# A change to a kernel

A Trainium2 kernel in Tile for eight cores. Each change is traced through the code before it is run; then its result is given, and at the end why.

## The inputs

From the reference program:

~~~python
D_MODEL = 1024
BATCH = 1
SEQ = 512
DEPTH = 1
N_HEADS = 8
HEAD_DIM = 64
N_KV_GROUPS = 2
HEADS_PER_GROUP = N_HEADS // N_KV_GROUPS
ATTN_WIDTH = N_HEADS * HEAD_DIM
KV_WIDTH = N_KV_GROUPS * HEAD_DIM
CMP_BLOCK = 32
CMP_STRIDE = 16
CMP_HIDDEN = 128
SEL_BLOCK = 64
SEL_TOP = 16
WINDOW = 512
Q_CHUNK = 64
FORCE_BONUS = 1.0e4
NEG_INF = -1.0e30
CONV_CH = 512
CONV_WIDTH = 31
FFN_DIM = 2816
FFN_CONV_WIDTH = 3
NORM_EPS = 1e-6
IN_SIZES = (ATTN_WIDTH, KV_WIDTH, KV_WIDTH, KV_WIDTH, KV_WIDTH, KV_WIDTH, KV_WIDTH,
            3 * N_HEADS, 2 * CONV_CH, 2 * D_MODEL)
N_IN = sum(IN_SIZES)
kernel_name = "hybrid_nsa_conformer_convffn"
_drawn_inputs = setup_float32
def setup_float32(seed: int = 0) -> dict:
    key = jax.random.key(0)
    keys = jax.random.split(key, 32)
    counter = [0]
    f32 = jnp.float32
    def nxt():
        k = keys[counter[0]]
        counter[0] += 1
        return k
    def dense(shape, fan_in):
        return jax.random.normal(nxt(), shape, f32) * fan_in ** -0.5
    def gain(shape):
        return 1.0 + 0.05 * jax.random.normal(nxt(), shape, f32)
    def small(shape, scale=0.02):
        return scale * jax.random.normal(nxt(), shape, f32)
    L = DEPTH
    return {
        "x": jax.random.normal(nxt(), (BATCH, SEQ, D_MODEL), f32),
        "norm1_g": gain((L, D_MODEL)),
        "w_in": dense((L, D_MODEL, N_IN), D_MODEL),
        "cmp_pe_k": small((L, CMP_BLOCK, HEAD_DIM), 0.1),
        "cmp_pe_v": small((L, CMP_BLOCK, HEAD_DIM), 0.1),
        "cmp_k_w1": dense((L, CMP_BLOCK * HEAD_DIM, CMP_HIDDEN), CMP_BLOCK * HEAD_DIM),
        "cmp_k_w2": dense((L, CMP_HIDDEN, HEAD_DIM), CMP_HIDDEN),
        "cmp_v_w1": dense((L, CMP_BLOCK * HEAD_DIM, CMP_HIDDEN), CMP_BLOCK * HEAD_DIM),
        "cmp_v_w2": dense((L, CMP_HIDDEN, HEAD_DIM), CMP_HIDDEN),
        "w_attn_br": dense((L, ATTN_WIDTH, D_MODEL), ATTN_WIDTH),
        "conv_dw_w": dense((L, CONV_WIDTH, CONV_CH), CONV_WIDTH),
        "conv_dw_b": small((L, CONV_CH)),
        "conv_ln_g": gain((L, CONV_CH)),
        "conv_ln_b": small((L, CONV_CH)),
        "w_conv_br": dense((L, CONV_CH, D_MODEL), CONV_CH),
        "w_out": dense((L, D_MODEL, D_MODEL), D_MODEL),
        "norm2_g": gain((L, D_MODEL)),
        "ffn_w_up": dense((L, D_MODEL, 2 * FFN_DIM), D_MODEL),
        "ffn_dw_w": dense((L, FFN_CONV_WIDTH, 2 * FFN_DIM), FFN_CONV_WIDTH),
        "ffn_dw_b": small((L, 2 * FFN_DIM)),
        "ffn_w_down": dense((L, FFN_DIM, D_MODEL), FFN_DIM),
        "final_g": gain((D_MODEL,)),
    }
def setup_float32(seed=0):
    import zlib
    import numpy as np
    out = dict(_drawn_inputs(seed))
    spreads = {}
    factors = {'cmp_pe_k': 42.055,
     'cmp_pe_v': 3.037,
     'conv_dw_b': 3.883,
     'conv_ln_g': 2.867,
     'conv_ln_b': 8.0,
     'ffn_dw_b': 4.175,
     'cmp_k_w1': 2.701}
    for name, (base, spread) in spreads.items():
        noise = np.random.default_rng([zlib.crc32(name.encode()), seed]).standard_normal(out[name].shape)
        drawn = base * np.exp(spread * noise) if base else spread * noise
        out[name] = __import__('jax').numpy.asarray(drawn.astype(out[name].dtype))
    for name, factor in factors.items():
        out[name] = (out[name] * factor).astype(out[name].dtype)
    return out
def setup_inputs():
    return {k: jnp.asarray(v).astype(jnp.bfloat16) for k, v in setup_float32(0).items()}
~~~

## The kernel

This version passes the check below. Parts that the changes do not touch are left out, as marked.

~~~python
import numpy as np
import concourse.bass as bass
from concourse import mybir
from concourse.libnrt import PhysicalAddress
from concourse.masks import make_identity
from concourse.replica_groups import get_dma_mask_from_physical, logical_to_physical_core_id
BF = mybir.dt.bfloat16
F32 = mybir.dt.float32
ACT = mybir.ActivationFunctionType
ALU = mybir.AluOpType
AX = mybir.AxisListType
GROUPS = [list(range(8))]
EPS = 1e-6
NEG = -1.0e30
def input_shard_spec():
    return {}
def kernel(tc, ins, outs):
    nc = tc.nc
    V, S, P, T = nc.vector, nc.scalar, nc.gpsimd, nc.tensor
    pid = nc.sync.partition_id()
    pidv = nc.vector.partition_id()
    pidt = nc.tensor.partition_id()
# ... lines 23 to 28 left out
    SYNC = mybir.DependencyInfo(mybir.DependencyClass.Sync, mybir.DependencyReason.DATA)
    with tc.sbuf_pool(name="c", bufs=1) as cp, tc.sbuf_pool(name="wk", bufs=3) as wk, \
         tc.psum_pool(name="ps", bufs=1) as pp:
        def own_t(t, p):
            return t.rearrange("p (n l) -> p n l", l=16)[:, bass.ds((p % 4) // 2, 31), bass.ds((p % 2) * 8, 8)]
        def mm_ps(shape, name, tag="mm", bufs=4):
            return pp.tile(shape, F32, name=name, tag=tag, bufs=bufs)
        def tr_ps(shape, name, dt=BF):
            return pp.tile(shape, dt, name=name, tag="tr", bufs=2)
        def sb(shape, name, dt=BF):
            return cp.tile(shape, dt, name=name)
        def w2k(shape, name, dt=F32):
            return wk.tile(shape, dt, name=name, tag="w2k", bufs=8)
        def ld(out, in_, after=None):
            i = nc.sync.dma_start(out=out, in_=in_)
            if after is not None:
                tc.add_manual_dep(i.ins, after.ins.name, SYNC, reason="keep the DMA queue short")
            return i
        chain = []
        def ldc(out, in_, after=None):
            i = ld(out, in_, after)
            if len(chain) >= 3:
                tc.add_manual_dep(i.ins, chain[-3].ins.name, SYNC, reason="keep the DMA queue short")
            chain.append(i)
            return i
        zT = sb([128, 8, 64], "zT")
        oR = sb([128, 8, 64], "oR")
        gR = [sb([128, 8, 64], f"gR{i}") for i in range(2)]
        hidR = sb([128, 8, 62], "hidR", F32)
        PC = [range(0, 2), range(2, 4), range(4, 8)]
        h2T = [sb([128, len(p), 8, 64], f"h2T{i}") for i, p in enumerate(PC)]
        r2B = sb([128, 8, 64], "r2B", F32)
        PD = [range(0, 6), range(6, 8)]
        dnR = [[sb([128, 8, len(p), 32], f"dnR{h}{i}") for i, p in enumerate(PD)] for h in range(2)]
        w_ot = sb([128, 8, 1024], "w_ot")
        with tc.collective(replica_groups=GROUPS,
                           shared_outs=[zT[0:64], oR[0:64], gR[0][:], gR[1][:], hidR[:], r2B[:]] + [h[:] for h in h2T] + [d[:] for dh in dnR for d in dh] + [w_ot[:]],
                           sems=19) as cc, tc.manual_schedule():
            sem = list(cc.sems)
            def xchg(dst, src, **kw):
                s = sem.pop(0)
                inc = cc.remote_dma_broadcast_einops(dst, src, remote_sem=s, **kw)
                cc.wait_inc(s, inc, acquire=[dst])
            xr = [wk.tile([128, 1024], BF, name=f"xr{i}", tag="xr", bufs=4) for i in range(4)]
# ... lines 73 to 105 left out
            for u in range(2):
                ld(w_b[:, :, u, :], w_in[:, :, bass.ds(grp * 64 + (512 + 128 * u), 64)])
            for i, nm in enumerate(["k", "v"]):
                ld(pe8[:, 64 * i:64 * i + 64], ins[f"cmp_pe_{nm}"][0][bass.ds(lq * 8, 8), :])
            for u in range(2):
                ld(w_cv[:, :, u, :], w_in[:, :, bass.ds(pid * 64 + (1304 + 512 * u), 64)])
            for i, nm in enumerate(["k", "v"]):
                ld(w1[64 * i:64 * i + 64, :, :], ins[f"cmp_{nm}_w1"][0][bass.ds(lq * 512, 512), :].rearrange("(l d) h -> d l h", d=64))
            w_rows = lambda nm: ins[nm][0].rearrange("(k p) n -> p k n", p=128)
            def ld_rows(t, nm, i, after=None):
                ldc(t[:, i:i + 1, :], w_rows(nm)[:, i:i + 1, :], after)
            def ld_up(i, after=None):
                for av in range(2):
                    ldc(w_up[:, 2 * i:2 * i + 2, av, :], w_rows("ffn_w_up")[:, 2 * i:2 * i + 2, bass.ds(pid * 352 + 2816 * av, 352)], after)
# ... lines 120 to 136 left out
            V.memset(wz[:], 0.0)
            ident = sb([128, 128], "ident")
            make_identity(nc, ident[:])
            nhalf = sb([128, 4], "nhalf", F32)
            P.memset(nhalf[:], -0.5)
            ones32 = sb([128, 128], "ones32", F32)
            V.memset(ones32[:], 1.0)
            ones = sb([128, 128], "ones")
# ... lines 145 to 153 left out
            po = pp.tile([64, 512], F32, name="ps_o", tag="acc", bufs=1)
# ... lines 155 to 163 left out
            qd = sb([128, 512], "qd")
# ... lines 165 to 169 left out
            r1B = sb([128, 512], "r1B", F32)
            psr = pp.tile([128, 512], F32, name="ps_r", tag="u", bufs=1)
            def warm(n):
                for _ in range(n):
                    T.matmul(po[:], lhsT=wz[:, 0:64], rhs=wz[:], start=False, stop=False)
            def xtile(i):
                ps = tr_ps([128, 6, 128], "ps_xt")
                ps2 = pp.tile([128, 2, 128], BF, name="ps_xt2", tag="mm", bufs=4)
                for k in range(8):
                    T.transpose(ps[:, k, :] if k < 6 else ps2[:, k - 6, :], xr[i][:, 128 * k:128 * k + 128], ident[:])
                V.tensor_tensor(hT[:, 0:6, 128 * i:128 * i + 128], ps[:], g1T[:, 0:6].unsqueeze(2).broadcast_to([128, 6, 128]), ALU.mult)
                for k in range(6, 8):
                    S.activation(hT[:, k, 128 * i:128 * i + 128], ps2[:, k - 6, :], ACT.Copy, scale=g1T[:, k:k + 1])
            def xsq(i):
                junk = w2k([128, 1024], "junk", BF)
                ss = sb([128, 1], f"ss{i}", F32)
                S.activation(junk[:], xr[i][:], ACT.Square, accum_out=ss[:])
                m = sb([128, 1], f"m1{i}", F32)
                P.tensor_scalar(m[:], ss[:], 1.0 / 1024, EPS, ALU.mult, ALU.add)
                P.tensor_tensor(r1[:, i:i + 1], m[:], nhalf[:, 0:1], ALU.pow)
                d = sb([128, 128], f"d1{i}", F32)
                P.tensor_scalar(d[:], ident[:], r1[:, i:i + 1], None, ALU.mult)
                return d
            def xbcast(i, d):
                T.matmul(psr[:, 128 * i:128 * i + 128], lhsT=ones32[:], rhs=d[:], start=True, stop=True)
            def proj(w, sl, tag="mm", bufs=4, ps=None, ks=range(8)):
                n = sl.stop - sl.start
                if ps is None:
                    ps = mm_ps([128, n], "ps_p", tag, bufs)
                for k in ks:
                    T.matmul(ps[:], lhsT=w(k), rhs=hT[:, k, sl], start=(k == 0), stop=(k == 7))
                return ps
            def pv(h):
                ps = mm_ps([128, 2, 131], "ps_v")
                for kt in range(2):
                    for k in range(8):
                        T.matmul(ps[:, kt, :], lhsT=hT[:, k, 256 * h + 128 * kt:256 * h + 128 * kt + 128], rhs=w_v[:, k, :], start=(k == 0), stop=(k == 7))
                return ps
            def pve(h, ps):
                for kt in range(2):
                    i = 2 * h + kt
                    S.activation(gt[:, i, :], ps[:, kt, 128:131], ACT.Tanh, scale=r1h[:, i:i + 1])
                for kt in range(2):
                    i = 2 * h + kt
                    S.activation(vR[:, i, :], ps[:, kt, 0:128], ACT.Copy, scale=r1[:, i:i + 1])
# ... lines 215 to 218 left out
            H = [slice(0, 256), slice(256, 512)]
            FULL = slice(0, 512)
# ... lines 221 to 223 left out
            def attn_s(i):
                n = 128 * (i + 1)
                pss = []
                for b in range(2):
                    ps = mm_ps([128, 512], "ps_s")
                    T.matmul(ps[:, 0:n], lhsT=qd[64 * b:64 * b + 64, 128 * i:128 * i + 128], rhs=ksw[64 * b:64 * b + 64, 0:n], start=True, stop=True)
                    pss.append(ps)
                return pss
            def attn_x(i, pss, bs=(0, 1)):
                n = 128 * (i + 1)
                for b in bs:
                    sneg = w2k([128, 512], "sneg")
                    nmx = wk.tile([128, 1], F32, name="nmx", bufs=8)
                    V.tensor_tensor_reduce(out=sneg[:, 0:n], in0=pss[b][:, 0:n], in1=master[:, 512 - n:512], scale=-1.0, scalar=3.0e38,
                                           op0=ALU.add, op1=ALU.min, accum_out=nmx[:])
                    pr = wk.tile([128, 512], BF, name="pr", bufs=8)
                    S.activation(pr[:, 0:n], sneg[:, 0:n], ACT.Exp, bias=nmx[:], scale=-1.0, accum_out=den[:, i, b:b + 1])
                    prs[i, b] = pr
            def attn_a(i):
                attn_x(i, attn_s(i))
            def co_a(i, n):
                V.reciprocal(co[:, i:i + n, :], den[:, i:i + n, :])
            def co_b(i, n):
                V.scalar_tensor_tensor(co[:, i:i + n, :], gt[:, i:i + n, 1:3], 1.0, co[:, i:i + n, :], ALU.add, ALU.mult)
            def attn_q(i, b):
                n = 128 * (i + 1)
                pq = wk.tile([128, 512], BF, name="pq", bufs=6)
                V.tensor_scalar(pq[:, 0:n], prs[i, b][:, 0:n], co[:, i, b:b + 1], None, ALU.mult)
                return pq
            def attn_t(i, pqs):
                prT = []
                for b in range(2):
                    pst = tr_ps([128, 4, 128], "ps_pt")
                    for kt in range(i + 1):
                        T.transpose(pst[:, kt, :], pqs[b][:, 128 * kt:128 * kt + 128], ident[:])
                    t = wk.tile([128, 4, 128], BF, name="prT", bufs=8)
                    if b == 0:
                        V.tensor_copy(t[:, 0:i + 1, :], pst[:, 0:i + 1, :])
                    else:
                        S.activation(t[:, 0:i + 1, :], pst[:, 0:i + 1, :], ACT.Copy)
                    prT.append(t)
                return prT
            def attn_c(i, prT):
                for b in range(2):
                    for kt in range(i + 1):
                        T.matmul(po[:, 128 * i:128 * i + 128], lhsT=vR[:, kt, 64 * b:64 * b + 64], rhs=prT[b][:, kt, :], start=False, stop=False)
# ... lines 270 to 275 left out
            d2 = xsq(2)
            psc0 = proj(lc, H[0])
            V.tensor_copy(w_q[:, :, 1, :], w_q[:, :, 0, :])
            xtile(3)
            V.tensor_scalar(master[:], dist[:], slope[:], None, ALU.mult)
            P.affine_select(master[:], master[:], pattern=[[-1, 512]], base=384, channel_multiplier=1, compare_op=ALU.is_ge, fill=NEG)
            xbcast(0, d0)
            xbcast(1, d1)
            S.activation(r1B[:, 0:256], psr[:, 0:256], ACT.Copy)
            d3 = xsq(3)
            V.tensor_tensor(ksw[:, H[0]], psc0[:], r1B[:, H[0]], ALU.mult)
            psq0 = proj(lqq, H[0])
            V.scalar_tensor_tensor(qd[:, H[0]], psq0[:], 0.125, r1B[:, H[0]], ALU.mult, ALU.mult)
            P.tensor_scalar(r1h[:], r1[:], 0.5, None, ALU.mult)
            P.tensor_copy(cw[:, 64:128], cw[:, 0:64])
            psc1 = proj(lc, H[1])
            distc = sb([128, 4, 31], "distc", F32)
            P.iota(distc[:], [[-128, 4], [16, 31]], base=31, channel_multiplier=-1, allow_small_or_imprecise_dtypes=True)
            mskc = sb([128, 4, 31], "mskc", F32)
            P.tensor_scalar(mskc[:], distc[:], 0.0, NEG, ALU.is_gt, ALU.mult)
            vrow = sb([128, 4], "vrow", F32)
            P.tensor_scalar(vrow[:], distc[:, :, 0], 0.0, None, ALU.is_le)
            biasc = sb([128, 4, 31], "biasc", F32)
            P.tensor_scalar(biasc[:], distc[:], slope[:], None, ALU.mult)
            P.tensor_tensor(biasc[:], biasc[:], mskc[:], ALU.add)
            pss0 = attn_s(0)
            attn_x(0, pss0)
            psq1 = proj(lqq, H[1])
            xbcast(2, d2)
            xbcast(3, d3)
            S.activation(r1B[:, 256:512], psr[:, 256:512], ACT.Copy)
            V.tensor_tensor(ksw[:, H[1]], psc1[:], r1B[:, H[1]], ALU.mult)
            pct = tr_ps([128, 40], "ps_cw")
            T.transpose(pct[:, 0:32], cw[:], ident[0:32, 0:32])
            T.transpose(pct[:, 32:40], pe8[:], ident[0:8, 0:8])
            cwT = sb([128, 32], "cwT", F32)
            attn_a(1)
            V.tensor_copy(cwT[:], pct[:, 0:32])
            id2 = sb([128, 64], "id2")
            for hh in range(2):
                P.tensor_scalar(id2[64 * hh:64 * hh + 64, :], ident[64 * hh:64 * hh + 64, 64 * hh:64 * hh + 64], 0.5, None, ALU.mult)
            for hh in range(2):
                n = 16 - hh
                P.tensor_tensor(dg[64 * hh:64 * hh + 64, 0:n, :], id2[64 * hh:64 * hh + 64, :].unsqueeze(1).broadcast_to([64, n, 64]),
                                cwT[64 * hh:64 * hh + 64, hh:31:2].unsqueeze(2).broadcast_to([64, n, 64]), ALU.mult)
            V.scalar_tensor_tensor(qd[:, H[1]], psq1[:], 0.125, r1B[:, H[1]], ALU.mult, ALU.mult)
            peT = sb([128, 8], "peT", F32)
            S.activation(peT[:], pct[:, 32:40], ACT.Copy)
            psb = tr_ps([128, 31, 8], "ps_b", F32)
            for k in range(8):
                T.matmul(psb[:], lhsT=lb(k), rhs=own_t(hT[:, k, :], pidt), start=(k == 0), stop=(k == 7))
            blk0 = sb([128, 8, 31], "blk0", F32)
            blk = sb([128, 8, 31], "blk")
            V.tensor_tensor(blk0[:], psb[:].rearrange("p n l -> p l n"), own_t(r1B[:], pidv).rearrange("p n l -> p l n"), ALU.mult)
            V.tensor_tensor(blk[:], blk0[:], peT[:].unsqueeze(2).broadcast_to([128, 8, 31]), ALU.add)
            attn_a(2)
            pscv = proj(lcv, FULL, "u", 1)
            psh = [tr_ps([128, 31], "ps_h", F32) for i in range(2)]
            for l in range(8):
# ... lines 335 to 344 left out
            ag = w2k([128, 512], "ag")
            V.tensor_tensor(ag[:], pscv[:], r1B[:], ALU.mult)
            thc = w2k([64, 512], "thc")
            S.activation(thc[:], ag[64:128, :], ACT.Tanh, scale=0.5)
            pv0 = pv(0)
            pve(0, pv0)
            pss3 = attn_s(3)
            pv1 = pv(1)
            V.scalar_tensor_tensor(z2[0:64, 30:542], thc[:], 1.0, ag[0:64, :], ALU.add, ALU.mult)
            attn_x(3, pss3, (0,))
            V.tensor_copy(z2[64:128, 29:541], z2[0:64, 30:542])
            co_a(0, 2)
            hid = sb([128, 62], "hid", F32)
            V.tensor_reduce(hid[:], hidR[:, bass.ds((pidv // 4) * 4, 4), :].rearrange("p r n -> p n r"), AX.X, ALU.add)
            co_b(0, 2)
            t1 = sb([128, 62], "t1", F32)
            S.activation(t1[:], hid[:], ACT.Square, scale=0.044715 ** 0.5)
            q0 = [attn_q(0, 0)]
            V.scalar_tensor_tensor(t1[:], t1[:], 1.0, hid[:], ALU.add, ALU.mult)
            S.activation(t1[:], t1[:], ACT.Tanh, scale=0.7978845608028654)
            q0.append(attn_q(0, 1))
            q1 = [attn_q(1, b) for b in range(2)]
            pve(1, pv1)
            ge = sb([128, 2, 31], "ge")
            V.scalar_tensor_tensor(ge[:].rearrange("p i n -> p (i n)"), t1[:], 1.0, hid[:], ALU.add, ALU.mult)
            psd = pp.tile([128, 256], F32, name="ps_dw", tag="u", bufs=1)
            def dwconv(taps):
                for i in taps:
                    for h in range(2):
                        T.matmul(psd[64 * h:64 * h + 64, :], lhsT=dg[:, i, :], rhs=z2[:, 256 * h + 2 * i:256 * h + 2 * i + 256], start=(i == 0), stop=(i == 15))
            dwconv(range(0, 8))
            prT0 = attn_t(0, q0)
            dwconv(range(8, 12))
            psm = mm_ps([128, 512], "ps_sm")
            pkc, pvc = psm[0:64, 0:31], psm[0:31, 32:96]
            pssc = psm[:, 96:220].rearrange("p (i n) -> p i n", n=31)
            pmu, pvar, prs_ = psm[:, 256:320], psm[0:64, 320:321], psm[:, 384:448]
            T.matmul(pkc, lhsT=w2[:, 0, :], rhs=ge[:, 0, :], start=True, stop=True)
            T.matmul(pvc, lhsT=ge[:, 1, :], rhs=w2[:, 1, :], start=True, stop=True)
            kcT = sb([64, 31], "kcT")
            V.tensor_scalar(kcT[:], pkc, 0.5, None, ALU.mult)
            vc = sb([31, 64], "vc")
            S.activation(vc[:], pvc, ACT.Copy, scale=0.5)
            psv = tr_ps([128, 24], "ps_vec")
            T.transpose(psv[:], vec[:], ident[0:24, 0:24])
            vecT = sb([128, 24], "vecT", F32)
            S.activation(vecT[:], psv[:], ACT.Copy)
            dwconv(range(12, 16))
            zO = sb([64, 512], "zO")
# ... lines 394 to 396 left out
            for i in range(4):
                T.matmul(pssc[:, i, :], lhsT=qd[0:64, 128 * i:128 * i + 128], rhs=kcT[:], start=True, stop=True)
            sc = sb([128, 4, 31], "sc", F32)
            V.tensor_tensor(sc[:], pssc, biasc[:], ALU.add)
            attn_x(3, pss3, (1,))
            mc = sb([128, 4], "mc", F32)
            V.tensor_reduce(mc[:], sc[:], AX.X, ALU.max)
            co_a(2, 1)
            V.tensor_tensor(sc[:], sc[:], mc[:].unsqueeze(2).broadcast_to([128, 4, 31]), ALU.subtract)
            co_b(2, 1)
            pc = sb([128, 4, 31], "pc")
# ... lines 408 to 410 left out
            lg0 = lambda k: w_gm[:, k, 0:128]
            lg1 = lambda k: w_gm[:, k, 128:256]
            psg0 = mm_ps([128, 512], "ps_g0")
            proj(lg0, FULL, ps=psg0, ks=range(0, 7))
            denc = sb([128, 4], "denc", F32)
            V.tensor_reduce(denc[:], pc[:], AX.X, ALU.add)
            zev = V.tensor_copy(zT[64:128, 0:8:2, :], zT[0:64, 1:8:2, :])
            for i in range(3, 8):
# ... lines 419 to 423 left out
            gtv = sb([128, 4], "gtv", F32)
            V.scalar_tensor_tensor(gtv[:], gt[:, :, 0], 1.0, vrow[:], ALU.add, ALU.mult)
            co_a(3, 1)
            V.tensor_tensor(coc[:], gtv[:], coc[:], ALU.mult)
            co_b(3, 1)
            prT2 = attn_t(2, q2)
            for i in range(4):
                T.matmul(pmu, lhsT=ones[:], rhs=zT[:, 2 * i, :], start=(i == 0), stop=(i == 3))
            pcs = sb([128, 4, 31], "pcs")
            V.tensor_tensor(pcs[:], pc[:], coc[:].unsqueeze(2).broadcast_to([128, 4, 31]), ALU.mult)
            zc = sb([128, 4, 64], "zc", F32)
            V.scalar_tensor_tensor(zc[:], pmu.unsqueeze(1).broadcast_to([128, 4, 64]), -1.0 / 512, zz, ALU.mult, ALU.add)
            zq = sb([128, 4, 64], "zq")
            S.activation(zq[:], zc[:], ACT.Square)
            q3 = [attn_q(3, b) for b in range(2)]
            lnT = sb([128, 8], "lnT", F32)
            V.tensor_scalar(lnT[:], vecT[:, 16:24], 0.5, None, ALU.mult)
            g2T, gfT = vecT[:, 0:8], vecT[:, 8:16]
            attn_c(0, prT0)
            attn_c(1, prT1)
            proj(lg0, FULL, ps=psg0, ks=range(7, 8))
            psct = tr_ps([31, 4, 128], "ps_ct")
            for i in range(4):
                T.transpose(psct[:, i, :], pcs[:, i, :], ident[:])
            psxt = tr_ps([128, 8, 64], "ps_xt2")
            for k in range(8):
                T.transpose(psxt[:, k, :], x_own[:, 128 * k:128 * k + 128], ident[0:64, 0:64])
            x2T = sb([128, 8, 64], "x2T")
            S.activation(x2T[:], psxt[:], ACT.Copy, scale=2.0)
            for i in range(4):
                T.matmul(pvar, lhsT=zq[:, i, :], rhs=ones[:, 0:1], start=(i == 0), stop=(i == 3))
            psg1 = mm_ps([128, 512], "ps_g1")
            proj(lg1, FULL, ps=psg1, ks=range(0, 3))
            rv = sb([64, 1], "rv", F32)
            V.tensor_scalar(rv[:], pvar, 1.0 / 512, EPS, ALU.mult, ALU.add)
            rvr = sb([64, 1], "rvr", F32)
            P.tensor_tensor(rvr[:], rv[:], nhalf[0:64, 0:1], ALU.pow)
            dln = sb([64, 64], "dln", F32)
            P.tensor_scalar(dln[:], ident[0:64, 0:64], rvr[:], None, ALU.mult)
            pcT = sb([31, 512], "pcT")
            V.tensor_copy(pcT[:], psct[:].rearrange("p i q -> p (i q)"))
            gO = sb([128, 2, 512], "gO")
            gtmp = [w2k([128, 512], f"gtmp{j}") for j in range(2)]
            prT3 = attn_t(3, q3)
            V.tensor_tensor(gtmp[0][:], psg0[:], r1B[:], ALU.mult)
            S.activation(gO[:, 0, :], gtmp[0][:], ACT.Tanh, scale=0.5)
            xchg(gR[0][:], gO[:, 0, :], rearrange="R p (S f) -> S p R f")
            proj(lg1, FULL, ps=psg1, ks=range(3, 4))
            V.tensor_tensor(zc[:], zc[:], lnT[:, 0:4].unsqueeze(2).broadcast_to([128, 4, 64]), ALU.mult)
            attn_c(2, prT2)
            T.matmul(prs_, lhsT=ones32[0:64, :], rhs=dln[:], start=True, stop=True)
            V.tensor_tensor(zc[:], zc[:], prs_.unsqueeze(1).broadcast_to([128, 4, 64]), ALU.mult)
            proj(lg1, FULL, ps=psg1, ks=range(4, 8))
            attn_c(3, prT3)
            T.matmul(po[:], lhsT=vc[:], rhs=pcT[:], start=False, stop=True)
            V.tensor_tensor(zc[:], zc[:], lnT[:, 4:8].unsqueeze(2).broadcast_to([128, 4, 64]), ALU.add)
            tz = sb([128, 4, 64], "tz", F32)
            S.activation(tz[:], zc[:], ACT.Tanh)
            V.tensor_tensor(gtmp[1][:], psg1[:], r1B[:], ALU.mult)
            oS = sb([64, 512], "oS")
            oev = S.activation(oS[:], po[:], ACT.Copy, scale=0.5)
            xchg(oR[0:64], oS[:], rearrange="R p (S f) -> S p R f")
            S.activation(gO[:, 1, :], gtmp[1][:], ACT.Tanh, scale=0.5)
            xchg(gR[1][:], gO[:, 1, :], rearrange="R p (S f) -> S p R f")
            ld_up(1, oev)
            ld_up(2, oev)
            ld_up(3, oev)
            zs = sb([128, 4, 64], "zs")
            V.scalar_tensor_tensor(zs[:], tz[:], 1.0, zc[:], ALU.add, ALU.mult)
            psyc = pp.tile([128, 8, 64], F32, name="ps_yc", tag="u", bufs=1)
            for n in range(8):
                for i in range(4):
                    T.matmul(psyc[:, n, :], lhsT=w_cb[:, i, 128 * n:128 * n + 128], rhs=zs[:, i, :], start=(i == 0), stop=(i == 3))
            V.tensor_copy(oR[64:128, 0:8:2, :], oR[0:64, 1:8:2, :])
            w_u4 = sb([128, 8, 2, 64], "w_u4")
            w_u5 = sb([128, 8, 2, 32], "w_u5")
            psya = [mm_ps([128, 4, 64], f"ps_ya{i}") for i in range(2)]
            mT = sb([128, 8, 64], "mT")
            ma = w2k([128, 8, 64], "ma")
            mb = w2k([128, 8, 64], "mb")
            V.scalar_tensor_tensor(mb[:], gR[0][:], 1.0, psyc[:], ALU.add, ALU.mult)
            psx = [mm_ps([128, 2, 64], "ps_x10"), mm_ps([128, 2, 64], "ps_x11"), pp.tile([128, 4, 64], F32, name="ps_x12", tag="acc", bufs=1)]
            for hf in range(2):
                sl = slice(4 * hf, 4 * hf + 4)
                for n in range(4 * hf, 4 * hf + 4):
                    for i in range(4):
                        T.matmul(psya[hf][:, n % 4, :], lhsT=w_at[:, i, 128 * n:128 * n + 128], rhs=oR[:, 2 * i, :], start=(i == 0), stop=(i == 3))
                if hf == 1:
                    for p, ns in zip(psx, PC):
                        T.matmul(p[:].rearrange("p n f -> p (n f)"), lhsT=ident[:], rhs=x2T[:, ns.start:ns.stop, :].rearrange("p n f -> p (n f)"), start=True, stop=False)
                V.scalar_tensor_tensor(ma[:, sl, :], gR[1][:, sl, :], 1.0, psya[hf][:], ALU.add, ALU.mult)
                V.tensor_tensor(mT[:, sl, :], ma[:, sl, :], mb[:, sl, :], ALU.add)
            psfw = tr_ps([128, 3, 8], "ps_fw")
            for i in range(3):
                m = 128 if i < 2 else 96
                T.transpose(psfw[0:m, i, :], fw[:, 128 * i:128 * i + m], ident[0:8, 0:8])
            fwT = sb([128, 2, 8], "fwT", F32)
            S.activation(fwT[:], psfw[:, 0:2, :], ACT.Copy)
# ... lines 522 to 526 left out
            dummy = sb([1, 4], "dummy", F32)
            S.activation(dummy[:], nhalf[0:1, :], ACT.Silu)
            fdg4 = sb([128, 3, 128], "fdg4")
            P.tensor_tensor(fdg4[:], ident[:].unsqueeze(1).broadcast_to([128, 3, 128]), fwS[:, 0, 0:3].unsqueeze(2).broadcast_to([128, 3, 128]), ALU.mult)
            fdg = sb([128, 3, 64], "fdg")
            for h in range(2):
                P.tensor_tensor(fdg[64 * h:64 * h + 64, :, :], ident[64 * h:64 * h + 64, 64 * h:64 * h + 64].unsqueeze(1).broadcast_to([64, 3, 64]),
                                fwS[64 * h:64 * h + 64, 1, 0:3].unsqueeze(2).broadcast_to([64, 3, 64]), ALU.mult)
            x1 = sb([128, 8, 64], "x1", F32)
            x1g = sb([128, 8, 64], "x1g")
            sq2 = sb([128, 8, 64], "sq2")
            def w_out_part(i, ks):
                for n in PC[i]:
                    for k in ks:
                        T.matmul(psx[i][:, n - PC[i].start, :], lhsT=w_ot[:, k, 128 * n:128 * n + 128], rhs=mT[:, k, :], start=False, stop=(k == 7 and n == PC[i].stop - 1))
            for i in range(3):
                w_out_part(i, range(0, 4))
            for i in range(3):
                w_out_part(i, range(4, 8))
                sl = slice(PC[i].start, PC[i].stop)
                V.scalar_tensor_tensor(x1g[:, sl, :], psx[i][:], 0.5, g2T[:, sl].unsqueeze(2).broadcast_to([128, len(PC[i]), 64]), ALU.mult, ALU.mult)
                xchg(h2T[i][:], x1g[:, sl, :], repeat="R p k f -> S p k R f")
                S.activation(sq2[:, sl, :], psx[i][:], ACT.Square, scale=0.5)
            for i in range(3):
                sl = slice(PC[i].start, PC[i].stop)
                V.tensor_scalar(x1[:, sl, :], psx[i][:], 0.5, None, ALU.mult)
            psw = pp.tile([128, 512], F32, name="ps_warm", tag="u", bufs=1)
            def warm2(n):
                for _ in range(n):
                    T.matmul(psw[:], lhsT=wz[:, 0:128], rhs=wz[:], start=True, stop=True)
            tiles = [(i, av) for i in range(2) for av in range(2)]
            pus = [pp.tile([128, 512], F32, name="ps_u", tag="mm", bufs=4) for t in range(4)] + \
                  [pp.tile([128, 512], F32, name="ps_u4", tag="u", bufs=1), pp.tile([128, 512], F32, name="ps_u5", tag="acc", bufs=1)]
            acts = [sb([128, 512], f"act{i}") for i in range(3)]
            us = {}
            pcs_ = {}
            def up(t, pcs=(0, 1, 2)):
                for pc in pcs:
                    for k in PC[pc]:
                        lhsT = w_up[:, k, tiles[t][1], 128 * tiles[t][0]:128 * tiles[t][0] + 128] if t < 4 else w_u4[:, k, :, :].rearrange("p a c -> p (a c)")
                        T.matmul(pus[t][:], lhsT=lhsT, rhs=h2T[pc][:, k - PC[pc].start, :, :].rearrange("p r f -> p (r f)"), start=(k == 0), stop=(k == 7))
            def up5(ks):
                for k in ks:
                    for h in range(2):
                        pc = 2 if h else k // 2
                        T.matmul(pus[5][64 * h:64 * h + 64, :], lhsT=w_u5[:, 4 * h + k, :, :].rearrange("p a c -> p (a c)"),
                                 rhs=h2T[pc][:, 4 * h + k - PC[pc].start, :, :].rearrange("p r f -> p (r f)"), start=(k == 0), stop=(k == 3))
            pss2 = pp.tile([64, 1], F32, name="ps_ss2", tag="tr", bufs=2)
            warm2(2)
            for k in range(8):
                T.matmul(pss2[:], lhsT=sq2[:, k, :], rhs=ones[:, 0:1], start=(k == 0), stop=(k == 7))
            m2 = sb([64, 1], "m2", F32)
            V.tensor_scalar(m2[:], pss2[:], 1.0 / 1024, EPS, ALU.mult, ALU.add)
            r2 = sb([64, 1], "r2", F32)
            P.tensor_tensor(r2[:], m2[:], nhalf[0:64, 0:1], ALU.pow)
            d2n = sb([64, 64], "d2n", F32)
            V.tensor_scalar(d2n[:], ident[0:64, 0:64], r2[:], None, ALU.mult)
            up(0, (0,))
            up(1, (0,))
            pb2 = pp.tile([128, 64], F32, name="ps_n2b", tag="tr", bufs=2)
            T.matmul(pb2[:], lhsT=ones32[0:64, :], rhs=d2n[:], start=True, stop=True)
            r2O = sb([128, 64], "r2O", F32)
            rev = V.tensor_copy(r2O[:], pb2[:])
            xchg(r2B[:], r2O[:], repeat="R p f -> S p R f")
            r2f = r2B[:].rearrange("p r f -> p (r f)")
            for i in range(3):
                m = 128 if i < 2 else 96
                ldc(w_dn[0:m, i, :], ins["ffn_w_down"][0][bass.ds(pid * 352 + 128 * i, m), :], rev)
            up(0, (1,))
            up(1, (1,))
            for av in range(2):
                P.tensor_copy(w_u4[:, :, av, :], w_up[:, :, av, 256:320])
            for av in range(2):
                P.tensor_copy(w_u5[:, :, av, :], w_up[:, :, av, 320:352])
            def scale(t):
                u = wk.tile([128, 512], BF, name="u_ffn", bufs=4)
                V.tensor_tensor(u[:], pus[t][:], r2f[:], ALU.mult)
                us[t] = u
            def fwc(t):
                return fwT[:, tiles[t][0], 4 * tiles[t][1]:4 * tiles[t][1] + 4] if t < 4 else fwS[:, 0, :]
            zs_ = {}
            def conv_z(t):
                for j in (1, 0):
                    zs_[t, j] = wk.tile([128, 512], BF, name="z_ffn", tag="w2k", bufs=8)
                    S.activation(zs_[t, j][:], us[t][:], ACT.Copy, scale=fwc(t)[:, j:j + 1])
            def conv_y(t):
                pcs_[t] = wk.tile([128, 512], BF, name="y_ffn", tag="pr", bufs=8)
                V.tensor_scalar(pcs_[t][:], us[t][:], fwc(t)[:, 2:3], fwc(t)[:, 3:4], ALU.mult, ALU.add)
            def conv_a(t, js=(1, 0)):
                for j in js:
                    sh = 2 - j
                    V.tensor_tensor(pcs_[t][:, sh:], pcs_[t][:, sh:], zs_[t, j][:, 0:512 - sh], ALU.add)
            def conv4():
                pc = tr_ps([128, 512], "ps_c4", F32)
                for j in (2, 1, 0):
                    sh = 2 - j
                    T.matmul(pc[:, sh:512], lhsT=fdg4[:, j, :], rhs=us[4][:, 0:512 - sh], start=(j == 2), stop=(j == 0))
                pcs_[4] = pc
            def conv5():
                pc = tr_ps([64, 512], "ps_c3", F32)
                for j in (2, 1, 0):
                    sh = 2 - j
                    T.matmul(pc[:, sh:512], lhsT=fdg[:, j, :], rhs=us[5][:, 0:512 - sh], start=(j == 2), stop=(j == 0))
                pcs_[5] = pc
            sls = {}
            def silu(t, m=128, bias=0.0):
                sls[t] = wk.tile([128, 512], BF, name="sl", tag="w2k", bufs=8)
                S.activation(sls[t][0:m, :], pcs_[t][0:m, :], ACT.Silu, bias=bias)
            def gate(i):
                V.tensor_tensor(acts[i][:], sls[2 * i][:], pcs_[2 * i + 1][:], ALU.mult)
            up(0, (2,))
            scale(0)
            conv_z(0)
            up(1, (2,))
            conv_y(0)
            scale(1)
            conv_z(1)
            conv_y(1)
            up(2)
            conv_a(0)
            silu(0)
            scale(2)
            conv_z(2)
            conv_a(1)
            up(3)
            conv_y(2)
            gate(0)
            conv_a(2, (1,))
            scale(3)
            conv_a(2, (0,))
            conv_z(3)
            silu(2)
            up(4)
            conv_y(3)
            scale(4)
            conv_a(3, (1,))
            up5(range(0, 4))
            scale(5)
            conv_a(3, (0,))
            gate(1)
            def new_pd(n):
                if n < 4:
                    return mm_ps([128, 256], "ps_d")
                if n < 6:
                    return pp.tile([128, 256], F32, name=f"ps_d{n}", tag=("u", "acc")[n - 4], bufs=1)
                return tr_ps([128, 256], f"ps_d{n}", F32)
            pds = [None] * 8
            def down(n, i, h):
                m = 128 if i < 2 else 96
                if i == 0:
                    pds[n] = new_pd(n)
                T.matmul(pds[n][:], lhsT=w_dn[0:m, i, 128 * n:128 * n + 128], rhs=acts[i][0:m, :].rearrange("p (r h f) -> p h r f", r=8, h=2)[:, h],
                         start=(i == 0), stop=(i == 2))
# ... lines 680 to 685 left out
            silu(4, 64, fwS[0:64, 0, 3:4])
            V.scalar_tensor_tensor(acts[2][0:64, :], pcs_[4][64:128, :], fwS[64:128, 0, 3:4], sls[4][0:64, :], ALU.add, ALU.mult)
            silu(5, 32, fwS[0:32, 1, 3:4])
            V.scalar_tensor_tensor(acts[2][64:96, :], pcs_[5][32:64, :], fwS[32:64, 1, 3:4], sls[5][0:32, :], ALU.add, ALU.mult)
            S.activation(dummy[:], ones32[0:1, 0:4], ACT.Sqrt)
            for n in range(6):
                down(n, 1, 0)
# ... lines 693 to 698 left out
            sq3 = sb([128, 8, 64], "sq3")
            pss3 = [None, None]
            pf = [None, None]
            FS = [slice(32 * h, 32 * h + 32) for h in range(2)]
            pr2 = {}
            def red(h, pc):
                npc = len(PD[pc])
                pr2[h, pc] = mm_ps([128, npc, 32], "ps_red")
                for r in range(8):
                    T.matmul(pr2[h, pc][:].rearrange("p n f -> p (n f)"), lhsT=ident[:], rhs=dnR[h][pc][:, r, :, :].rearrange("p n f -> p (n f)"), start=(r == 0), stop=(r == 7))
            def resid(h, pc):
                sl, fs = slice(PD[pc].start, PD[pc].stop), FS[h]
                V.tensor_tensor(x2[:, sl, fs], pr2[h, pc][:], x1[:, sl, fs], ALU.add)
                S.activation(sq3[:, sl, fs], x2[:, sl, fs], ACT.Square)
                V.tensor_tensor(x2g[:, sl, fs], x2[:, sl, fs], gfT[:, sl].unsqueeze(2).broadcast_to([128, len(PD[pc]), 32]), ALU.mult)
            def sums(h, pc):
                if pc == 0:
                    pss3[h] = pp.tile([128, 1], F32, name="ps_ss3", tag=("u", "acc")[h], bufs=1)
                    pf[h] = tr_ps([128, 256], "ps_f")
                for k in PD[pc]:
                    for c in range(4):
                        T.matmul(pss3[h][32 * c:32 * c + 32, :], lhsT=sq3[:, k, FS[h]], rhs=ones[:, 0:1], start=(k == 0), stop=(k == 7))
            def turn(h, pc):
                for k in PD[pc]:
                    c = k // 2
                    T.transpose(pf[h][32 * c:32 * c + 32, 128 * (k % 2):128 * (k % 2) + 128], x2g[:, k, FS[h]], ident[:])
            fin = [w_ot[32 * h:32 * h + 32] for h in range(2)]
            def final(h):
                m3 = sb([128, 1], f"m3{h}", F32)
                S.activation(m3[:], pss3[h][:], ACT.Sqrt, scale=1.0 / 1024, bias=epsT[:])
                r3 = sb([128, 1], f"r3{h}", F32)
                V.reciprocal(r3[:], m3[:])
                fO = sb([128, 256], f"fO{h}")
                V.tensor_scalar(fO[:], pf[h][:], r3[:], None, ALU.mult)
                groups = [range(0, 2), range(2, 4)] if h == 0 else [range(q, q + 1) for q in range(4)]
                fsem = [sem.pop(0) for g in groups]
# ... lines 735 to 752 left out
            def down_half(h, pc):
                dnO[h, pc] = hT[:].rearrange("p k (a c) -> p (k a) c", a=2)[:, 8 * h + PD[pc].start:8 * h + PD[pc].stop, :]
                for nn, n in enumerate(PD[pc]):
                    for i in (range(2, 3) if h == 0 and n < 7 else range(3)):
                        down(n, i, h)
                    if nn % 2 == 1:
                        S.activation(dnO[h, pc][:, nn], pds[n][:], ACT.Copy)
                    else:
                        V.tensor_copy(dnO[h, pc][:, nn], pds[n][:])
                xchg(dnR[h][pc][:], dnO[h, pc], rearrange="R p n (S f) -> S p R n f")
# ... lines 763 to 785 left out
~~~

## The check

Each version is built for the chip and then run in the instruction-level simulator with its race detector on. The run must end, and the outputs must be finite and agree with the reference within bounds. A version can fail by a data race, a semaphore race, a deadlock, NaN or inf, wrong values, a read of memory that it has not written, or a refusal by the build. The simulator fills memory that was never written with NaN and refuses most reads of bytes that still belong to an earlier tile. Tile gives a tile its slot at its first write; tiles of one tag take their slots in the order in which the code first writes them, while other ready work may be reordered; a deadlock over slots is found when the kernel is built.

## Change 1, to the kernel above

~~~diff
--- before.py
+++ after.py
@@ -305,6 +305,7 @@
             xbcast(3, d3)
             S.activation(r1B[:, 256:512], psr[:, 256:512], ACT.Copy)
             V.tensor_tensor(ksw[:, H[1]], psc1[:], r1B[:, H[1]], ALU.mult)
+            V.scalar_tensor_tensor(qd[:, H[1]], psq1[:], 0.125, r1B[:, H[1]], ALU.mult, ALU.mult)
             pct = tr_ps([128, 40], "ps_cw")
             T.transpose(pct[:, 0:32], cw[:], ident[0:32, 0:32])
             T.transpose(pct[:, 32:40], pe8[:], ident[0:8, 0:8])
@@ -318,7 +319,6 @@
                 n = 16 - hh
                 P.tensor_tensor(dg[64 * hh:64 * hh + 64, 0:n, :], id2[64 * hh:64 * hh + 64, :].unsqueeze(1).broadcast_to([64, n, 64]),
                                 cwT[64 * hh:64 * hh + 64, hh:31:2].unsqueeze(2).broadcast_to([64, n, 64]), ALU.mult)
-            V.scalar_tensor_tensor(qd[:, H[1]], psq1[:], 0.125, r1B[:, H[1]], ALU.mult, ALU.mult)
             peT = sb([128, 8], "peT", F32)
             S.activation(peT[:], pct[:, 32:40], ACT.Copy)
             psb = tr_ps([128, 31, 8], "ps_b", F32)
@@ -378,7 +378,7 @@
             psm = mm_ps([128, 512], "ps_sm")
             pkc, pvc = psm[0:64, 0:31], psm[0:31, 32:96]
             pssc = psm[:, 96:220].rearrange("p (i n) -> p i n", n=31)
-            pmu, pvar, prs_ = psm[:, 256:320], psm[0:64, 320:321], psm[:, 384:448]
+            pmu, pvar = psm[:, 256:320], psm[:, 384:448]
             T.matmul(pkc, lhsT=w2[:, 0, :], rhs=ge[:, 0, :], start=True, stop=True)
             T.matmul(pvc, lhsT=ge[:, 1, :], rhs=w2[:, 1, :], start=True, stop=True)
             kcT = sb([64, 31], "kcT")
@@ -451,15 +451,13 @@
             x2T = sb([128, 8, 64], "x2T")
             S.activation(x2T[:], psxt[:], ACT.Copy, scale=2.0)
             for i in range(4):
-                T.matmul(pvar, lhsT=zq[:, i, :], rhs=ones[:, 0:1], start=(i == 0), stop=(i == 3))
+                T.matmul(pvar, lhsT=ones[:], rhs=zq[:, i, :], start=(i == 0), stop=(i == 3))
             psg1 = mm_ps([128, 512], "ps_g1")
             proj(lg1, FULL, ps=psg1, ks=range(0, 3))
-            rv = sb([64, 1], "rv", F32)
+            rv = sb([128, 64], "rv", F32)
             V.tensor_scalar(rv[:], pvar, 1.0 / 512, EPS, ALU.mult, ALU.add)
-            rvr = sb([64, 1], "rvr", F32)
-            P.tensor_tensor(rvr[:], rv[:], nhalf[0:64, 0:1], ALU.pow)
-            dln = sb([64, 64], "dln", F32)
-            P.tensor_scalar(dln[:], ident[0:64, 0:64], rvr[:], None, ALU.mult)
+            rvr = sb([128, 64], "rvr", F32)
+            P.tensor_tensor(rvr[:], rv[:], nhalf[:, 0:1].broadcast_to([128, 64]), ALU.pow)
             pcT = sb([31, 512], "pcT")
             V.tensor_copy(pcT[:], psct[:].rearrange("p i q -> p (i q)"))
             gO = sb([128, 2, 512], "gO")
@@ -471,25 +469,26 @@
             proj(lg1, FULL, ps=psg1, ks=range(3, 4))
             V.tensor_tensor(zc[:], zc[:], lnT[:, 0:4].unsqueeze(2).broadcast_to([128, 4, 64]), ALU.mult)
             attn_c(2, prT2)
-            T.matmul(prs_, lhsT=ones32[0:64, :], rhs=dln[:], start=True, stop=True)
-            V.tensor_tensor(zc[:], zc[:], prs_.unsqueeze(1).broadcast_to([128, 4, 64]), ALU.mult)
-            proj(lg1, FULL, ps=psg1, ks=range(4, 8))
+            V.tensor_tensor(zc[:], zc[:], rvr[:].unsqueeze(1).broadcast_to([128, 4, 64]), ALU.mult)
+            proj(lg1, FULL, ps=psg1, ks=range(4, 6))
             attn_c(3, prT3)
             T.matmul(po[:], lhsT=vc[:], rhs=pcT[:], start=False, stop=True)
+            proj(lg1, FULL, ps=psg1, ks=range(6, 8))
             V.tensor_tensor(zc[:], zc[:], lnT[:, 4:8].unsqueeze(2).broadcast_to([128, 4, 64]), ALU.add)
             tz = sb([128, 4, 64], "tz", F32)
             S.activation(tz[:], zc[:], ACT.Tanh)
-            V.tensor_tensor(gtmp[1][:], psg1[:], r1B[:], ALU.mult)
+            zs = sb([128, 4, 64], "zs")
+            V.scalar_tensor_tensor(zs[:], tz[:], 1.0, zc[:], ALU.add, ALU.mult)
             oS = sb([64, 512], "oS")
             oev = S.activation(oS[:], po[:], ACT.Copy, scale=0.5)
             xchg(oR[0:64], oS[:], rearrange="R p (S f) -> S p R f")
-            S.activation(gO[:, 1, :], gtmp[1][:], ACT.Tanh, scale=0.5)
+            for h in range(2):
+                V.tensor_tensor(gtmp[1][:, H[h]], psg1[:, H[h]], r1B[:, H[h]], ALU.mult)
+                S.activation(gO[:, 1, H[h]], gtmp[1][:, H[h]], ACT.Tanh, scale=0.5)
             xchg(gR[1][:], gO[:, 1, :], rearrange="R p (S f) -> S p R f")
             ld_up(1, oev)
             ld_up(2, oev)
             ld_up(3, oev)
-            zs = sb([128, 4, 64], "zs")
-            V.scalar_tensor_tensor(zs[:], tz[:], 1.0, zc[:], ALU.add, ALU.mult)
             psyc = pp.tile([128, 8, 64], F32, name="ps_yc", tag="u", bufs=1)
             for n in range(8):
                 for i in range(4):
@@ -571,22 +570,14 @@
                         pc = 2 if h else k // 2
                         T.matmul(pus[5][64 * h:64 * h + 64, :], lhsT=w_u5[:, 4 * h + k, :, :].rearrange("p a c -> p (a c)"),
                                  rhs=h2T[pc][:, 4 * h + k - PC[pc].start, :, :].rearrange("p r f -> p (r f)"), start=(k == 0), stop=(k == 3))
-            pss2 = pp.tile([64, 1], F32, name="ps_ss2", tag="tr", bufs=2)
+            pss2 = pp.tile([128, 64], F32, name="ps_ss2", tag="tr", bufs=2)
             warm2(2)
             for k in range(8):
-                T.matmul(pss2[:], lhsT=sq2[:, k, :], rhs=ones[:, 0:1], start=(k == 0), stop=(k == 7))
-            m2 = sb([64, 1], "m2", F32)
+                T.matmul(pss2[:], lhsT=ones[:], rhs=sq2[:, k, :], start=(k == 0), stop=(k == 7))
+            m2 = sb([128, 64], "m2", F32)
             V.tensor_scalar(m2[:], pss2[:], 1.0 / 1024, EPS, ALU.mult, ALU.add)
-            r2 = sb([64, 1], "r2", F32)
-            P.tensor_tensor(r2[:], m2[:], nhalf[0:64, 0:1], ALU.pow)
-            d2n = sb([64, 64], "d2n", F32)
-            V.tensor_scalar(d2n[:], ident[0:64, 0:64], r2[:], None, ALU.mult)
-            up(0, (0,))
-            up(1, (0,))
-            pb2 = pp.tile([128, 64], F32, name="ps_n2b", tag="tr", bufs=2)
-            T.matmul(pb2[:], lhsT=ones32[0:64, :], rhs=d2n[:], start=True, stop=True)
             r2O = sb([128, 64], "r2O", F32)
-            rev = V.tensor_copy(r2O[:], pb2[:])
+            rev = P.tensor_tensor(r2O[:], m2[:], nhalf[:, 0:1].broadcast_to([128, 64]), ALU.pow)
             xchg(r2B[:], r2O[:], repeat="R p f -> S p R f")
             r2f = r2B[:].rearrange("p r f -> p (r f)")
             for i in range(3):
~~~

### Trace

1. Hunks in order.
 - Hunk 1/2: the write of `qd[:, H[1]]` moves ahead of `pct` and `attn_a(1)`. It touches `psq1` (tag mm), `r1B` and `qd`.
 - Hunk 3: `prs_` goes, and `pvar` becomes `psm[:, 384:448]`.
 - Hunk 4: the variance matmul swaps operands, `rv`/`rvr` become [128, 64], and `dln` goes.
 - Hunk 5: the `prs_` matmul goes and `zc` is multiplied by `rvr`. `psg1` is split 4-5 and 6-7, `zs` moves up, and `gtmp[1]` and `gO[:, 1]` are done in halves.
 - Hunk 6: `pss2` becomes [128, 64] with swapped operands. `d2n` and `pb2` go, `r2O` comes from Pool, and the lines `up(0, (0,))` and `up(1, (0,))` go.

2. Can the `qd` write run early? It reads `psq1`, written by `psq1 = proj(lqq, H[1])` above it, and `r1B[:, 256:512]`, written two lines above. `attn_a(1)` reads `qd[:, 128:256]`, inside H[0], so its operand is untouched. `attn_a(2)` reads 256:384 later, as before. Tag mm holds `psc1`, the two tiles of `pss0`, and `psq1`. The move only frees `psq1` sooner, so the two `ps_s` tiles of `attn_s(1)` wait on nothing new. This closes.

3. Variance. `lhsT=ones[:]` is [128, 128] and `rhs=zq[:, i, :]` is [128, 64], both bf16, so the output is [128, 64] and fits `psm[:, 384:448]`. Each partition receives the sum over 128 channels for each token, and i = 0..3 covers 512. That matches the 1/512 scale. Does `start=True` at i = 0 disturb a neighbour in the `psm` bank? The Trainium skill's PSUM page says the clear covers the bits of the whole bank but not the data. The open groups matter, then: `pkc`, `pvc`, `pssc` and `pmu` were all closed earlier, and `zq` itself depends on `pmu` through `zc`. None adds afterwards. Closed.

4. `rv` is written by Vector from PSUM into SBUF. `rvr` is computed by Pool from two SBUF operands, `rv` and `nhalf[:, 0:1].broadcast_to([128, 64])`. `nhalf` is [128, 4], all set to -0.5, so all 128 partitions are present. No Pool operand lies in PSUM. `rvr[:].unsqueeze(1).broadcast_to([128, 4, 64])` aligns token with token. Both Vector inputs start at partition 0. The old diagonal and ones32 product gave the same row on every partition, so the value agrees.

5. `psg1` trips: ks 0-2 with start at 0, then 3, then 4-5, then 6-7 with stop at 7. Every k occurs once. `attn_c(3)` and the `vc` matmul between them write `po`, in another tag. Order by engine: Scalar has the tanh for `tz`, then `oS`, then the `gO` halves. Vector has the `zc` add, then `zs` (needs `tz`), then the `gtmp[1]` halves. TensorE finishes `po` before ks 6-7 and needs neither `zs` nor `gO` for that. Is there a cycle? Scalar waits on Vector for the `zc` add and for `gtmp`, and Vector waits on Scalar for `tz`, which lies between the two. None is formed.

6. The halves h = 0 and h = 1 cover 0:256 and 256:512 of `gtmp[1]`, `psg1`, `r1B` and `gO[:, 1]`. The following `xchg(gR[1][:], ...)` reads all 512 after both. The `sem.pop(0)` order stays gR0, oR, gR1, so the semaphore use is unchanged. `psyc` reads `zs`, which is written earlier than before.

7. Second norm. `pss2` is [128, 64] with `lhsT=ones[:]` and `rhs=sq2[:, k, :]`, k = 0..7, start at 0 and stop at 7. `sq2` is written for slices 0:2, 2:4 and 4:8. `m2` goes to SBUF, and Pool raises it to -0.5 into `r2O` [128, 64]. `rev` is now the Pool instruction, which still provides the name that `ldc(..., rev)` depends on. Removing `pb2` takes one tile from tag tr. `pss2` is released after `m2`, and the later `ps_c4` and `ps_c3` get the two slots. That half of the hunk closes.

8. The two removed `up` calls: are they placed elsewhere? The header says 22 lines become 14, and the printed lines of the hunk add up to 14: three context, `pss2`, `warm2`, `for`, matmul, `m2`, `tensor_scalar`, `r2O`, `rev`, `xchg`, `r2f`, `for`. No plus line contains `up(`. The remaining calls for tiles 0 and 1 are `up(0, (1,))`, `up(1, (1,))`, `up(0, (2,))` and `up(1, (2,))`. A left-out line cannot hold a replacement, because no hunk changes one.

9. Run `up` for t = 0. With pc = 1, k takes 2 and 3. With pc = 2, k takes 4, 5, 6 and 7. `start=(k == 0)` is false on all six. `pus[0]` therefore never has a matmul with `start=True`, and rows 0-255 of the 1024-deep contraction are absent. The same holds for `pus[1]`. By contrast `up(2)`, `up(3)` and `up(4)` use all three pieces and begin at k = 0.

10. What does k = 2 find in the bank? `pus[0]` is in tag mm, where the latest tiles are `ps_ya0`, `ps_ya1`, `ps_x10` and `ps_x11`. The PSUM page says that a matmul without the first flag adds where the bit is set. `psya[0]` issues four groups, n = 0..3, each with a start. The last one clears the bank and then sets columns 192:256. `ps_ya1` ends alike. `ps_x10` and `ps_x11` are opened by one 128-column matmul with `start=True`, so bits 0:128 stay set. Whichever of these slots is taken, some columns have set bits over data of a previous tile. The first matmul of `pus[0]` adds to those bytes before anything in the new tile wrote them. Elsewhere it overwrites, with k = 0 and 1 missing.

11. Could the stale bytes be harmless zeros? `ps_ya` holds attention branch sums and `ps_x10` the residual, so no. `scale(0)` then multiplies the full 512 columns by `r2f`, `silu(0)` and `gate(0)` consume both tiles, and `acts[0]` goes into `down`. Even without a refusal at the accumulate, a quarter of the contraction is missing from 128 of the 352 gate and value channels on each core, which no bound would hide.

12. Weighing: the rewrites of both norms and the reordered tail look sound. The certain fault on every schedule is the loss of `up(0, (0,))` and `up(1, (0,))`. It has two faces. The earlier one is the accumulate at k = 2 onto bytes still belonging to an earlier mm tile, which a simulator that follows the written bits should refuse. If it does not count the accumulate as a read, the outputs are finite and wrong. The forecast is a refused read of another tile's data, with wrong values as the close alternative.

Verdict before the run: it reads memory that it has not written, or goes out of bounds (chance of passing: 3 in 100).

### Result

The version read memory that it had not written, or went out of bounds.

~~~text
concourse.bass_interp.WorkerFailure: Worker process crashed during simulation: 1 (exit code 1)
Worker 1 raised RuntimeError: Attempt to read data for psum tensor ps_u_992 (id: 54) accessed memory that's potentially conflicting with
- ps_ya0_841 (line 35, id: 47)
~~~

## Trying a fix

Steps 8 to 10 found it. The tile reading, ps_u_992 (id 54), is one of `pus`; the conflicting owner is ps_ya0_841 (id 47, line 35). With piece 0 gone, `start=(k == 0)` never fires for `up(0, ...)` or `up(1, ...)`. The two calls must return before `up(0, (1,))`.

~~~diff
--- before.py
+++ after.py
@@ -577,4 +577,6 @@
             m2 = sb([128, 64], "m2", F32)
             V.tensor_scalar(m2[:], pss2[:], 1.0 / 1024, EPS, ALU.mult, ALU.add)
+            up(0, (0,))
+            up(1, (0,))
             r2O = sb([128, 64], "r2O", F32)
             rev = P.tensor_tensor(r2O[:], m2[:], nhalf[:, 0:1].broadcast_to([128, 64]), ALU.pow)
~~~

Tiles 0 and 1 again run k = 0 to 7 once each, open with a start and clear the bank's bits before k = 2. The calls stand after the `pss2` matmuls, so the new Pool chain for `r2O` depends on nothing later. No slot or semaphore is added. The remaining risk is a fault in the rewritten norms or the split `psg1` tail that the crash hid; none appears in the printed lines. Chance of passing: 90 in 100.

The patched version passed the check.

The pass confirms that restoring the two `up` calls closes the refused read; it was not run on a chip. The patch cures the fault and gives up only the removal of those two lines. "Must return before `up(0, (1,))`" is too strong about the place: every k has to run once, but only each tile's k = 0 matmul with `start` has to come first in its tile, so `up(1, (0,))` need only precede `up(1, (1,))`. No hunk was tested alone.

## Why change 1 failed

The rule, from the Trainium skill's PSUM page and the refusal in the run: a matmul without the first flag adds where the written bit is set, and the simulator refuses that read when another tile owns the bytes.

Before the change, `up(0, (0,))` and `up(1, (0,))` protected these lines: their k = 0 matmuls cleared the bank's bits.

A chip (not run) would be harmed: stale sums would be added in the columns whose bits were left set, and k = 0 and 1 would be missing from both tiles everywhere.

The trace in hindsight. The forecast was right, by the right cause. Steps 8 to 10 decided it, and they hold: no `up(` among the 14 resulting lines of the hunk, six matmuls per tile with `start` false, and set bits at columns 192:256 left in the slot. The counts of step 11 hold too: a quarter of the contraction, and 128 of 352 channels on each of the gate and value sides. Step 7 says `ps_c4` and `ps_c3` "get the two slots", though the calls of `conv4` and `conv5` are not printed. The refusal settles step 12's doubt whether the checker counts an accumulate as a read. It says nothing of the norm rewrites of steps 3, 4 and 7; the patched version kept them and passed, so together they agree with the reference within bounds.

To carry over. When a change removes code around split accumulation calls, list the k values that each PSUM tile still receives, and confirm that none is missing and that the one carrying `start=True` comes first. If that one is missing, work out which written bits the slot's previous tile left set.
